# Hybrid attention block with gated merge and top-4 mixture of experts

A Trainium2 kernel in Tile, and a series of changes to it. Each change is traced through the code, then its result is given.

The kernel normalizes and modulates the input, runs two attention branches with gates, merges them, and then routes 512 tokens to 32 experts with four experts per token. Most large products split each operand into a `float32r` high part and a remainder and add three PE matmuls in PSUM, while ACT, DVE and POOL evacuate, split and scale. For each expert, one-hot matmuls turn token ranks into up to 128 row indices, POOL gathers those rows of `h2d` into one of two `xg` buffers, and the scaled result is scatter-added into `out2`. Weight blocks stream through nine recycled SBUF places, and a `tc.If` block handles experts that receive more than 128 tokens. Tiles of one tag share a fixed number of slots, and the generated semaphores order tracked reads and writes that conflict, while two PE instructions on one tile get queue order only.

## The inputs

The reference program's inputs, by name, type and shape:

~~~text
x: float32 [1, 512, 1024]
c: float32 [1, 1024]
ctx: float32 [1, 256, 1024]
c_ctx: float32 [1024]
w_ada: float32 [1, 1024, 6144]
b_ada: float32 [1, 6144]
norm_attn: float32 [1, 1024]
w_in: float32 [1, 1024, 4352]
q_norm_a: float32 [1, 64]
k_norm_a: float32 [1, 64]
q_norm_b: float32 [1, 64]
k_norm_b: float32 [1, 64]
lambda_q1: float32 [1, 64]
lambda_k1: float32 [1, 64]
lambda_q2: float32 [1, 64]
lambda_k2: float32 [1, 64]
subln_b: float32 [1, 128]
w_oa: float32 [1, 512, 1024]
w_ob: float32 [1, 512, 1024]
w_out: float32 [1, 1024, 1024]
norm_mlp: float32 [1, 1024]
router_w: float32 [1, 1024, 32]
router_b: float32 [1, 32]
w_gate: float32 [1, 32, 1024, 1024]
b_gate: float32 [1, 32, 1024]
w_up: float32 [1, 32, 1024, 1024]
b_up: float32 [1, 32, 1024]
w_down: float32 [1, 32, 1024, 1024]
b_down: float32 [1, 32, 1024]
~~~

## The kernel

This version passes the check below. Parts that the changes do not touch are left out, as marked.

~~~python
import math
from contextlib import ExitStack
import concourse.bass as bass
import concourse.tile as tile
from concourse import mybir
from concourse._compat import with_exitstack
FT = mybir.dt.float32
FR = mybir.dt.float32r
BF = mybir.dt.bfloat16
I32 = mybir.dt.int32
AF = mybir.ActivationFunctionType
OP = mybir.AluOpType
AX = mybir.AxisListType.X
PSUM = bass.MemoryType.PSUM
DRAM = bass.MemoryType.DRAM
T, TC, D, E = 512, 256, 1024, 32
NK = D // 128
HD = 64
EPS, SUBLN_EPS = 1e-6, 1e-5
LAM_INIT = 0.2
LIMIT, ALPHA = 7.0, 1.702
G_MAX = LIMIT / (1.0 + math.exp(-ALPHA * LIMIT))
QA, KA, VA, QB, KB, VB, GA, GB = 0, 512, 640, 768, 1280, 1792, 2304, 3328
# ... lines 24 to 29 left out
):
    nc = tc.nc
    PE, ACT, DVE, POOL, SP = nc.tensor, nc.scalar, nc.vector, nc.gpsimd, nc.sync
# ... lines 33 to 35 left out
    dram = ctx.enter_context(tc.tile_pool(name="dram", bufs=1, space=DRAM))
    h2d = dram.tile([T, D], FT, name="h2d")
    const = ctx.enter_context(tc.tile_pool(name="const", bufs=1))
    def open_pool(name, side=None, space=None, stack=None):
        s = stack if stack is not None else ctx
        kw = {}
        if side:
            kw["side"] = side
        if space:
            kw["space"] = space
        return s.enter_context(tc.tile_pool(name=name, bufs=1, **kw))
    def mm(o, l, r, start, stop):
        PE.matmul(o, l, r, start=start, stop=stop)
    def rep(ap, n):
        return ap[:, None, :].to_broadcast([ap.shape[0], n, ap.shape[1]])
    def col(ap, n):
        return ap[:, :, None].to_broadcast([ap.shape[0], ap.shape[1], n])
    marks = const.tile([128, 2, 128], FT, name="marks")
    SP.dma_start(marks, marks_in.rearrange("p (a q) -> p a q", a=2))
    ident = marks[:, 0]
    identr = const.tile([128, 128], FR, name="identr")
    DVE.tensor_copy(identr, ident)
    before = const.tile([128, 128], BF, name="before")
    DVE.tensor_copy(before, marks[:, 1])
    ones_b = const.tile([128, 128], BF, name="ones_b")
    DVE.memset(ones_b, 1.0)
    ones_f = const.tile([128, 128], FT, name="ones_f")
    DVE.memset(ones_f, 1.0)
    iota_e = const.tile([128, E], FT, name="iota_e")
    POOL.iota(iota_e, pattern=[[1, E]], base=0, channel_multiplier=0, allow_small_or_imprecise_dtypes=True)
    slots1 = const.tile([128, 128], FT, name="slots1")
    POOL.iota(slots1, pattern=[[1, 128]], base=1, channel_multiplier=0, allow_small_or_imprecise_dtypes=True)
    aux = const.tile([128, 4, 2, E], FT, name="aux")
    POOL.iota(aux[:, :, 0], pattern=[[128, 4], [0, E]], base=-T, channel_multiplier=1,
              allow_small_or_imprecise_dtypes=True)
    rkm = const.tile([128, 4, E], FT, name="rkm")
    Wov = const.tile([128, 4, E], FT, name="Wov")
    ones_e = const.tile([128, E], FT, name="ones_e")
    DVE.memset(ones_e, 1.0)
    cmax = const.tile([128, 1], I32, name="cmax")
    sil = const.tile([128, NK, 2], FT, name="sil")
    gst = ExitStack()
    gv = open_pool("gv", "left", stack=gst)
    wst = ExitStack()
    wp = open_pool("wp", "left", stack=wst)
    acc2 = gv.tile([128, 2, D], FT, name="acc")
    acc = [acc2[:, j] for j in range(2)]
    right = ExitStack()
    base = open_pool("base", "right", stack=right)
    gA = [base.tile([128, 4, T], FT, name=f"g{j}") for j in range(2)]
    yA = base.tile([128, 4, T], FT, name="y")
    rsq = base.tile([128, 4, 16], FT, name="rsq")
    gsub = base.tile([128, 1], FT, name="gsub")
    nlam = base.tile([128, 1], FT, name="nlam")
    cp = open_pool("cp", "right", stack=right)
    cTH = cp.tile([128, NK, TC], FR, name="cH")
    cTL = cp.tile([128, NK, TC], FR, name="cL")
    hst = ExitStack()
    hp = open_pool("hp", "right", stack=hst)
    hTH = hp.tile([128, NK, T], FR, name="hTH")
    hraw = [hp.tile([128, T], FT, name=f"l{k}") for k in range(NK)]
    rst = ExitStack()
    rop = open_pool("rop", "right", stack=rst)
    rope = rop.tile([128, 4, 2, 4, HD], FT, name="rope")
    gains = rop.tile([128, 4, HD], FT, name="gains")
    def load_raw(ap, a, b):
        raw = wp.tile([128, a, b], FT, name="wraw", bufs=3)
        SP.dma_start(raw, ap)
        return raw
    def split_w(raw, sub=None):
        a, b = raw.shape[1], raw.shape[2]
        h = wp.tile([128, a, b], FR, name="wh", bufs=4)
        l = wp.tile([128, a, b], FR, name="wl", bufs=4)
        ACT.copy(h, raw)
        (sub or DVE).tensor_sub(l, raw, h)
        return h, l
    def load_w(ap, a, b, sub=None):
        return split_w(load_raw(ap, a, b), sub)
    def rsqrt(pool, v, y, n, bufs=2):
        t = pool.tile([128, n], FT, name=f"rs_t{n}", bufs=bufs)
        DVE.tensor_scalar(y.bitcast(I32), v.bitcast(I32), 1, None, op0=OP.logical_shift_right)
        DVE.tensor_scalar(y.bitcast(I32), y.bitcast(I32), -1.0, float(0x5F3759DF), op0=OP.mult, op1=OP.add)
        for _ in range(3):
            DVE.scalar_tensor_tensor(t, y, -0.5, y, op0=OP.mult, op1=OP.mult)
            DVE.tensor_mul(t, t, v)
            DVE.scalar_tensor_tensor(y, t, 1.5, y, op0=OP.add, op1=OP.mult)
# ... lines 122 to 124 left out
    cr = sp.tile([41, 128], FT, name="cr")
    SP.dma_start(cr, rows_in)
    chans = sp.tile([128, 8, HD], FT, name="h32", bufs=2)
    ACT.dma_start(chans, chans_in.to_broadcast([128, 8 * HD]).rearrange("p (j d) -> p j d", d=HD))
    rt = sp.tile([128, 2, 4, HD], FT, name="h32", bufs=2)
    ACT.dma_start(rt, rope_in.rearrange("p (a i d) -> p a i d", a=2, i=4))
    DVE.tensor_copy(gains, chans[:, 0:4])
    xin = sp.tile([128, 4, D], FT, name="xin")
    cin = sp.tile([128, 2, D], FT, name="cin")
    p_cols = ps.tile([128, 64], FT, name="pc", bufs=1)
    PE.transpose(p_cols[:, :41], cr, ident[:41, :41])
    cols = sp.tile([128, 41], FT, name="cols")
# ... lines 137 to 143 left out
    sil4 = sp.tile([128, NK, 4], FT, name="sil4")
    DVE.memset(sil4, 0.0)
    silr = sp.tile([128, NK, 4], FR, name="silr")
# ... lines 147 to 150 left out
    ms = sp.tile([128, 8], FT, name="ms")
    rr = sp.tile([128, 8], FT, name="rr")
    def normalized(src, nt, o):
        v, r = ms[:, o:o + nt], rr[:, o:o + nt]
        junk = sp.tile([128, D], FT, name="junk", bufs=1)
        for i in range(nt):
            ACT.activation(junk, src[:, i], AF.Square, scale=1.0 / 32.0, accum_out=v[:, i:i + 1])
        DVE.tensor_scalar(v, v, EPS, None, op0=OP.add)
        rsqrt(sp, v, r, nt)
        for i in range(nt):
            DVE.tensor_scalar(src[:, i], src[:, i], r[:, i:i + 1], None, op0=OP.mult)
    le = sp.tile([128, 2], FT, name="le")
    lp = sp.tile([128, 2, HD], FT, name="lp")
# ... lines 164 to 169 left out
    for j in range(4):
        POOL.tensor_mul(rope[:, j, 0], rt[:, 0], rep(gains[:, j], 4))
        g2 = gains[:, j].rearrange("p (d two) -> p d two", two=2)
        s4 = rt[:, 1].rearrange("p i (d two) -> p i d two", two=2)
        o2 = rope[:, j, 1].rearrange("p i (d two) -> p i d two", two=2)
        for a in range(2):
            POOL.tensor_mul(o2[:, :, :, a], s4[:, :, :, a], rep(g2[:, :, 1 - a], 4))
    def channels(ps, src, nt, k, dst, bufs):
        p = ps.tile([128, 4, 128], FT, name="ptr", bufs=bufs)
        for i in range(nt):
            PE.transpose(p[:, i], src[:, i, k * 128:(k + 1) * 128], ident)
        ACT.copy(dst, p[:, :nt].rearrange("p i t -> p (i t)"))
    p_mod = ps.tile([128, 4, 512], FT, name="pmod")
    p_mc = ps.tile([128, 16, 4], FT, name="pc", bufs=1)
    md = sp.tile([128, 16, 2], FT, name="md")
    def columns(hf):
        modr = sp.tile([4, 2, 512], FT, name="junk", bufs=1)
        for n in (2 * hf, 2 * hf + 1):
            (ACT.copy if n % 2 else DVE.tensor_copy)(modr[:, n % 2], p_mod[0:4, n])
            for j in range(4 * n, 4 * n + 4):
                PE.transpose(p_mc[:, j], modr[:, n % 2, (j % 4) * 128:(j % 4 + 1) * 128], ident[:4, :4])
        js = slice(8 * hf, 8 * hf + 8)
        pairs = p_mc[:, js].rearrange("p j (w a) -> p j w a", a=2)
        DVE.tensor_add(md[:, js], pairs[:, :, :, 0], col(cols[:, 24 + 8 * hf:32 + 8 * hf], 2))
        DVE.tensor_add(md[:, js], md[:, js], pairs[:, :, :, 1])
    for hf in range(2):
        for k in range(NK):
            w = w_ada[k * 128:(k + 1) * 128, hf * D:(hf + 1) * D].rearrange("p (o d) -> p o d", o=1)
            if k % 2:
                raw = sp.tile([128, 1, D], FT, name="araw", bufs=4)
                SP.dma_start(raw, w)
                for n in range(2):
                    mm(p_mod[0:4, 2 * hf + n], sil4[:, k], raw[:, 0, n * 512:(n + 1) * 512], False, k == NK - 1)
            else:
                h, l = load_w(w, 1, D)
                for n in range(2):
                    ns = slice(n * 512, (n + 1) * 512)
                    mm(p_mod[0:4, 2 * hf + n], silr[:, k], h[:, 0, ns], k == 0, False)
                    mm(p_mod[0:4, 2 * hf + n], silr[:, k], l[:, 0, ns], False, False)
            if hf == 0 and k == 1:
# ... lines 210 to 218 left out
    def group_aps(c0, width):
        return [w_in[kc * 256:(kc + 1) * 256, c0:c0 + width].rearrange("(a p) c -> p a c", p=128) for kc in range(4)]
    def load_group(c0, width):
        return [load_w(ap, 2, width) for ap in group_aps(c0, width)]
# ... lines 223 to 226 left out
    Ac = sp.tile([128, NK, 2], FT, name="Ac")
    DVE.scalar_tensor_tensor(Ac, md[:, 8:16], 1.0, col(cols[:, 16:24], 2), op0=OP.add, op1=OP.mult)
    pst.close()
    def modulated(raw, k, w, H, L):
        n = raw.shape[1]
        h = sp.tile([128, 512], FT, name="h32", bufs=2)
        ACT.activation(H, raw, AF.Identity, bias=Bc[:, k, w:w + 1], scale=Ac[:, k, w:w + 1])
        POOL.tensor_scalar(h[:, :n], raw, Ac[:, k, w:w + 1], Bc[:, k, w:w + 1], op0=OP.mult, op1=OP.add)
        DVE.tensor_sub(L(), h[:, :n], H)
    hTL = []
    def low(k):
        hTL.append(hp.tile([128, T], FR, name=f"l{k}"))
        return hTL[k]
    def rows(i, k):
        if i < 4:
            return hTH[:, k, i * 128:(i + 1) * 128], hTL[k][:, i * 128:(i + 1) * 128]
        return cTH[:, k, (i - 4) * 128:(i - 3) * 128], cTL[:, k, (i - 4) * 128:(i - 3) * 128]
    def product3(p, h, l, wh, wl, first, last):
        mm(p, h, wh, first, False)
        mm(p, h, wl, False, False)
        mm(p, l, wh, False, last)
    def product3g(p, wh, wl, h, l, first, last):
        mm(p, wh, h, first, False)
        mm(p, wl, h, False, False)
        mm(p, wh, l, False, last)
    late = []
    def flush(n=0):
        while len(late) > n:
            late.pop(0)()
    def row_product(p, ws, width, i, ks):
        for k in ks:
            wh, wl = ws[k // 2][0][:, k % 2], ws[k // 2][1][:, k % 2]
            h, l = rows(i, k)
            product3(p[:, :width], h, l, wh, wl, k == 0, k == NK - 1)
    def project(ps, ws, width, tiles, done, lag=1, then=None):
        out = None
        for i in tiles:
            p = ps.tile([128, 512], FT, name="pp", bufs=6)
            row_product(p, ws, width, i, range(NK))
            if i == tiles[-1] and then:
                out = then()
            late.append(done(i, p))
            flush(lag)
        return out
    def qk_post(pp, p, nh, j, i, is_q, bufs=2):
        n = nh * HD
        src = p[:, :n]
        sq = pp.tile([128, 512], FT, name="sq", bufs=bufs)
        ACT.activation(sq[:, :n], src, AF.Square, scale=0.125)
        v = pp.tile([128, nh], FT, name=f"v{nh}", bufs=2)
        DVE.reduce_sum(v, sq[:, :n].rearrange("p (h d) -> p h d", d=HD), axis=AX)
        DVE.tensor_scalar(v, v, EPS, None, op0=OP.add)
        r = pp.tile([128, nh], FT, name=f"y{nh}", bufs=2)
        rsqrt(pp, v, r, nh)
        s3 = src.rearrange("p (h d) -> p h d", d=HD)
        o = pp.tile([128, 512], FT, name="qr", bufs=2)
# ... lines 283 to 293 left out
        S = rope[:, j, 1, i].rearrange("p (d two) -> p d two", two=2)
# ... lines 295 to 299 left out
    def split2(dst, src):
        ACT.copy(dst[:, :, 0], src)
        POOL.tensor_sub(dst[:, :, 1], src, dst[:, :, 0])
    def heads_transposed(ps, src, dst, i):
        for hh in range(2):
            pt = ps.tile([128, 4, 128], FR, name="ptr", bufs=2)
            for h in range(4):
                PE.transpose(pt[:, h], src[:, 4 * hh + h].rearrange("p a d -> p (a d)"), identr)
            ACT.copy(dst[:, 4 * hh:4 * hh + 4, i * 128:(i + 1) * 128], pt)
    pj = ExitStack()
    ps = open_pool("psA", space=PSUM, stack=pj)
    p_kva = [ps.tile([128, 512], FT, name="pp", bufs=6) for _ in range(6)]
    w_kva = []
    for kc in range(4):
# ... lines 314 to 318 left out
        if kc == 1:
            normalized(cin, 2, 4)
            craw = sp.tile([128, NK, TC], FT, name="xin")
# ... lines 322 to 330 left out
    QTA = [base.tile([128, 4, T], FR, name=f"g{2 + j}") for j in range(2)]
    KHA = ap_.tile([128, 2, T + TC], FR, name="KHA")
    KLA = ap_.tile([128, 2, T + TC], FR, name="KLA")
    VAs = ap_.tile([128, 6, 2, 128], FR, name="VAs")
    pp = open_pool("pp", "right", stack=pj)
    def qa_done(i, p):
        o = qk_post(pp, p, 8, 0, i, True)
        q2 = pp.tile([128, 8, 2, HD], FR, name="q2", bufs=2)
        split2(q2, o)
        def pe():
            for hh in range(2):
                pt = ps.tile([128, 4, 128], FR, name="ptr", bufs=2)
                for h in range(4):
                    PE.transpose(pt[:, h], q2[:, 4 * hh + h].rearrange("p a d -> p (a d)"), identr)
                ACT.copy(QTA[hh][:, :, i * 128:(i + 1) * 128], pt)
        return pe
    def kva_done(i, p):
# ... lines 348 to 352 left out
        k2 = pp.tile([128, 2, 2, 2, HD], FR, name="k2", bufs=4)
        ACT.copy(k2[:, 0], o4)
        POOL.tensor_sub(k2[:, 1], o4, k2[:, 0])
        def pe():
            pt = ps.tile([128, 2, 2, 128], FR, name="ptr", bufs=2)
            for hl in range(2):
                for h in range(2):
                    PE.transpose(pt[:, hl, h], k2[:, hl, h].rearrange("p a d -> p (a d)"), identr)
            ACT.copy(KHA[:, :, i * 128:(i + 1) * 128], pt[:, 0])
            ACT.copy(KLA[:, :, i * 128:(i + 1) * 128], pt[:, 1])
# ... lines 363 to 366 left out
    for i in range(4):
        p = ps.tile([128, 512], FT, name="pp", bufs=6)
# ... lines 369 to 374 left out
    def gate_raws(c0, m):
        return load_raw(w_in[:, c0 + m * 128:c0 + (m + 1) * 128].rearrange("(k p) c -> p k c", p=128), NK, 128)
# ... lines 377 to 389 left out
    fill = gates(lambda m: ps.tile([128, T], FT, name="pp", bufs=6) if m == 0 else ps.tile([128, T], FT, name="pg", bufs=1),
# ... lines 391 to 398 left out
    def scores(ps, tp, q_of, kh, kl, rs, P, sm):
        S = ps.tile([128, 768], FT, name="S", bufs=2, padded_shape=[128, 1024])
        for n0, n1 in ((0, 512), (512, 768)):
            mm(S[:, n0:n1], q_of[0], kh[:, n0:n1], True, False)
            mm(S[:, n0:n1], q_of[1], kl[:, n0:n1], False, True)
        mx = tp.tile([128, 1], FT, name="mx", bufs=4)
        DVE.reduce_max(mx, S, axis=AX)
        nb = tp.tile([128, 1], FT, name="nb", bufs=4)
        DVE.tensor_scalar(nb, mx, rs, -1.0, op0=OP.mult, op1=OP.mult)
        ACT.activation(P, S, AF.Exp, bias=nb, scale=rs, accum_out=sm)
    def p_transposed(ps, Ps, kp):
        pt = ps.tile([128, 2, 256], FT, name="pt", bufs=2)
        for a in range(2):
            for qi in range(2):
                kt = 2 * kp + a
                PE.transpose(pt[:, a, qi * 128:(qi + 1) * 128], Ps[qi][:, kt * 128:(kt + 1) * 128], ident)
        return pt
    class UnitA:
        def __init__(self, qp, h):
            self.qp, self.h, self.kv, self.P, self.t = qp, h, h // 4, [], []
        def scores(self, qi):
            i, h = self.qp * 2 + qi, self.h
            P = tp.tile([128, 768], FT, name="P", bufs=6)
            sm = tp.tile([128, 1], FT, name="sm", bufs=4)
            qT = QTA[h // 4][:, h % 4, i * 128:(i + 1) * 128]
            scores(ps, tp, (qT, qT), KHA[:, self.kv], KLA[:, self.kv], rsq[:, i, h:h + 1], P, sm)
            r = tp.tile([128, 1], FT, name="r", bufs=4)
            DVE.reciprocal(r, sm)
            ACT.activation(P, P, AF.Copy, scale=r)
            self.P.append(P)
        def transpose(self, kp):
            pt = p_transposed(ps, self.P, kp)
            H = tp.tile([128, 2, 256], FR, name="ptH", bufs=3)
            L = tp.tile([128, 2, 256], FR, name="ptL", bufs=3)
            ACT.copy(H, pt)
            DVE.tensor_sub(L, pt, H)
            self.t.append((H, L))
        def values(self, kp):
            if kp == 0:
                self.yp = ps.tile([128, 256], FT, name="yp", bufs=1, padded_shape=[128, 512])
            H, L = self.t[kp]
            for a in range(2):
                kt = 2 * kp + a
                mm(self.yp, VAs[:, kt, self.kv], H[:, a], kt == 0, False)
                mm(self.yp, VAs[:, kt, self.kv], L[:, a], False, kt == 5)
        def end(self):
            tmp = tp.tile([64, 256], FT, name="ytmp", bufs=2)
            ACT.copy(tmp, self.yp[64:128])
            o = (self.h % 2) * 64
            DVE.tensor_add(yA[o:o + 64, self.h // 2, self.qp * 256:(self.qp + 1) * 256], self.yp[0:64], tmp)
# ... lines 449 to 473 left out
    KTB = bp.tile([128, 8, T + TC], FR, name="KTB")
    VBt = bp.tile([128, 6, 512], FT, name="VBt")
# ... lines 476 to 478 left out
    def kb_done(i, p):
        o = qk_post(pp, p, 8, 3, i, False, 1)
        k2 = pp.tile([128, 8, 2, HD], FR, name="q2", bufs=2)
        split2(k2, o)
        return lambda: heads_transposed(ps, k2, KTB, i)
    def vb_done(i, p):
        ACT.copy(VBt[:, i], p)
        return lambda: None
    def qb_done(i, p):
        o = qk_post(pp, p, 8, 2, i, True, 1)
        POOL.tensor_copy(QBt[:, i], o.rearrange("p h d -> p (h d)"))
        return lambda: None
    w = project(ps, load_group(KB, 512), 512, range(6), kb_done, then=lambda: load_group(VB, 512))
    w = project(ps, w, 512, range(6), vb_done, then=lambda: load_group(QB, 512))
    QBt = cp.tile([128, 4, 512], FT, name="cH")
    project(ps, w, 512, range(4), qb_done)
    flush()
    gB = [base.tile([128, 4, T], FT, name=f"g{2 + j}") for j in range(2)]
    fill = gates(lambda m: ps.tile([128, T], FT, name="pp", bufs=6), GB, gB, DVE)
# ... lines 498 to 501 left out
    def ada_begin(a, j):
        POOL.memset(a, 0.0)
        SP.dma_start(a[0:1], b_ada[:, (2 + j) * D:(3 + j) * D])
    def ada_rest(a, j, k):
        raw = load_raw(w_ada[k * 128:(k + 1) * 128, (2 + j) * D:(3 + j) * D].rearrange("p (o d) -> p o d", o=1), 1, D)
        DVE.scalar_tensor_tensor(a, raw[:, 0], sil[:, k, 0:1], a, op0=OP.mult, op1=OP.add)
    def ada_end(ps, a, scale):
        p = ps.tile([128, D], FT, name="py", bufs=1)
        for n in range(2):
            ns = slice(n * 512, (n + 1) * 512)
            mm(p[:, ns], ones_f, a[:, ns], True, True)
            ACT.activation(a[:, ns], p[:, ns], AF.Copy, scale=scale)
# ... lines 514 to 524 left out
    def out_raw(w, m2):
        return load_raw(w[:, m2 * 256:(m2 + 1) * 256].rearrange("(k p) c -> p k c", p=128), 4, 256)
# ... lines 527 to 541 left out
    acc.append(ac.tile([128, D], FT, name="ac"))
# ... lines 543 to 546 left out
    yAH = tp.tile([128, 4, T], FR, name="yAH")
    yAL = tp.tile([128, 4, T], FR, name="yAL")
    s1 = tp.tile([128, 16], FT, name="s1")
    yv = ps.tile([128, 512], FT, name="yv", bufs=1)
    yp, pv = yv[:, 0:256], yv[:, 256:272]
    def queries(u):
        h, i0 = u.h, 2 * u.qp
        q4 = QBt[:, i0:i0 + 2, h * 128:(h + 1) * 128].rearrange("p i (m d) -> p m i d", m=2)
        qds = [tp.tile([128, 2, 2, 2, HD], FR, name=f"qd{hl}", bufs=1) for hl in range(2)]
# ... lines 556 to 559 left out
        def pe():
            u.q = []
            for hl in range(2):
                QT = tp.tile([128, 2, 256], FR, name=f"qt{hl}", bufs=2)
                pq = ps.tile([128, 4, 128], FR, name="pt", bufs=2)
                for j in range(4):
                    PE.transpose(pq[:, j], qds[hl][:, j // 2, j % 2].rearrange("p a d -> p (a d)"), identr)
                ACT.copy(QT.rearrange("p m t -> p (m t)"), pq.rearrange("p i t -> p (i t)"))
                u.q.append(QT)
        return pe
    class UnitB:
        def __init__(self, h, qp):
            self.h, self.qp, self.P, self.t, self.pm = h, qp, [], [], []
        def scores(self, qi, m):
            i, h = self.qp * 2 + qi, self.h
            P = tp.tile([128, 768], FT, name="P", bufs=5)
            if m == 0:
                self.pm, self.sm = [], tp.tile([128, 1], FT, name="sm", bufs=4)
# ... lines 578 to 581 left out
            scores(ps, tp, (self.q[0][:, m, sl], self.q[1][:, m, sl]), kt, kt, rsq[:, i, rcol:rcol + 1], P,
                   self.sm if m else sums)
            self.pm.append(P)
            if m:
                r = tp.tile([128, 1], FT, name="r2", bufs=4)
# ... lines 587 to 590 left out
        def transpose(self, kp):
            pt = p_transposed(ps, self.P, kp)
            F = tp.tile([128, 2, 256], FT, name="ptF", bufs=3)
            ACT.copy(F, pt)
            self.t.append(F)
        def values(self, kp):
            for a in range(2):
                kt = 2 * kp + a
                mm(yp, VBt[:, kt, self.h * 128:(self.h + 1) * 128], self.t[kp][:, a], kt == 0, kt == 5)
        def end(self):
            h, qp = self.h, self.qp
            if qp == 0:
                yBt[h] = tp.tile([128, T], FT, name="yB", bufs=1)
            ACT.copy(yBt[h][:, qp * 256:(qp + 1) * 256], yp)
            sq = tp.tile([128, 256], FT, name="sqB", bufs=1)
            ACT.activation(sq, yp, AF.Square)
            def pe():
                for qi in range(2):
                    i = qp * 2 + qi
                    mm(pv[:, 4 * h + i:4 * h + i + 1], sq[:, qi * 128:(qi + 1) * 128], ones_f[:, 0:1], True, True)
                if qp:
                    subln(h)
            late.append(pe)
    yBt = {}
    def subln(h):
        hs = slice(4 * h, 4 * h + 4)
        v = tp.tile([128, 4], FT, name="v4", bufs=2)
        t = tp.tile([128, 4], FT, name="t4", bufs=2)
# ... lines 619 to 621 left out
        def pe():
            p = ps.tile([128, T], FT, name="pt", bufs=2)
            for i in range(4):
                mm(p[:, i * 128:(i + 1) * 128], t[:, i:i + 1].to_broadcast([128, 128]), ident, True, True)
            y = yBt[h]
            DVE.scalar_tensor_tensor(y, y, gsub, p, op0=OP.mult, op1=OP.mult)
            ACT.copy(yBH[:, h], y)
            DVE.tensor_sub(yBL[:, h], y, yBH[:, h])
        late.append(pe)
    def merge_a(m, p):
        g = gA[m // 4][:, m % 4]
        DVE.scalar_tensor_tensor(g, g, 1.0, p, op0=OP.add, op1=OP.mult)
    units = [UnitB(h, qp) for h in range(4) for qp in range(2)]
    q_first = queries(units[0])
    for k in range(4):
        ACT.copy(yAH[:, k], yA[:, k])
        POOL.tensor_sub(yAL[:, k], yA[:, k], yAH[:, k])
    fill = out_products(lambda m: ps.tile([128, T], FT, name="pg", bufs=1), w_oa, yAH, yAL, merge_a, POOL)
    q_first()
    yBH = cp.tile([128, 4, T], FR, name="cL")
    yBL = base.tile([128, 4, T], FR, name="y")
    prev = None
    n_ada = 0
    for j, u in enumerate(units + [None]):
        if u:
            u.scores(0, 0)
            u.scores(0, 1)
            ada_rest(acc[2], 2, j)
        flush()
        next(fill, None)
# ... lines 652 to 678 left out
    def merge_b(m, p):
# ... lines 680 to 682 left out
        if m % 4 == 3:
            j = m // 4
            h = base.tile([128, 4, T], FR, name=f"g{j}")
            l = base.tile([128, 4, T], FR, name="g2") if j else cp.tile([128, 4, T], FR, name="cH")
            for k in range(4):
                ACT.copy(h[:, k], gB[j][:, k])
                DVE.tensor_sub(l[:, k], gB[j][:, k], h[:, k])
            mTH.append(h)
            mTL.append(l)
    for _ in out_products(lambda m: ps.tile([128, 768], FT, name="S", bufs=2, padded_shape=[128, 1024])[:, :T],
# ... lines 693 to 696 left out
    ex, f1 = ExitStack(), ExitStack()
    rp = open_pool("rp", "right", stack=right)
    fp = open_pool("fp", "right", stack=f1)
    ps = open_pool("psM", space=PSUM, stack=ex)
    x1 = fp.tile([128, 4, D], FT, name="x1")
    gm_bc = rp.tile([128, D], FT, name="gm")
    for i in range(4):
        POOL.dma_start(x1[:, i], x2[i * 128:(i + 1) * 128])
    ga_bc, sh_bc, sc_bc = acc
    nm = fp.tile([128, D], FT, name="nm")
    POOL.dma_start(nm, norm_mlp.to_broadcast([128, D]))
    rw = fp.tile([128, NK, E], FT, name="rw")
    POOL.dma_start(rw, router_w[0].rearrange("(k p) e -> p k e", p=128))
    rb = fp.tile([128, E], FT, name="rb")
    POOL.dma_start(rb, router_b.to_broadcast([128, E]))
    ada_begin(gm_bc, 3)
    bias = rp.tile([64, 3, D], FR, name="bias")
    sel = rp.tile([64, E], FR, name="sel")
    DVE.tensor_copy(sel[0:32], identr[0:32, 0:32])
    DVE.tensor_copy(sel[32:64], identr[32:64, 32:64])
    def expert_bias(j, b):
        braw = fp.tile([32, D], FT, name="hT", bufs=1)
        POOL.dma_start(braw, b[0])
        if j == 1:
            DVE.tensor_scalar(braw, braw, 1.0, None, op0=OP.add)
        ACT.copy(bias[0:32, j], braw)
        DVE.tensor_sub(bias[32:64, j], braw, bias[0:32, j])
    def routed(i):
        xi = x1[:, i]
        ms = fp.tile([128, 1], FT, name="ms2", bufs=2)
        r = fp.tile([128, 1], FT, name="r1", bufs=2)
        h2 = fp.tile([128, D], FT, name="h2", bufs=2)
        DVE.scalar_tensor_tensor(ms, sqs[:, i, 0:1], EPS, sqs[:, i, 1:2], op0=OP.add, op1=OP.add)
        rsqrt(fp, ms, r, 1)
        DVE.scalar_tensor_tensor(h2, xi, r, sc_bc, op0=OP.mult, op1=OP.mult)
        DVE.tensor_add(h2, h2, sh_bc)
        (ACT if i == 3 else POOL).dma_start(h2d[i * 128:(i + 1) * 128], h2)
        POOL.dma_start(out2[i * 128:(i + 1) * 128], xi)
        lg = fp.tile([128, E], FT, name="lg", bufs=2)
        mk = fp.tile([128, E], FT, name="mk", bufs=2)
        m8 = fp.tile([128, 8], FT, name="m8", bufs=2)
        hT = fp.tile([128, NK, 128], FT, name="hT", bufs=1)
        def transposes():
            pt = ps.tile([128, NK, 128], FT, name="pt", bufs=1)
            for k in range(NK):
                PE.transpose(pt[:, k], h2[:, k * 128:(k + 1) * 128], ident)
            ACT.copy(hT, pt)
        def logits():
            py = ps.tile([128, D], FT, name="py", bufs=1)
            pl = py[:, 0:E]
            for k in range(NK):
                mm(pl, hT[:, k], rw[:, k], k == 0, k == NK - 1)
            DVE.tensor_add(lg, pl, rb)
            DVE.max(m8, lg)
            gt = fp.tile([128, E], FT, name="gt", bufs=2)
            eq = fp.tile([128, E], FT, name="eq", bufs=2)
            need = fp.tile([128, 1], FT, name="need", bufs=2)
            DVE.tensor_scalar(gt, lg, m8[:, 3:4], None, op0=OP.is_gt)
            DVE.tensor_scalar(eq, lg, m8[:, 3:4], None, op0=OP.is_equal)
            DVE.reduce_sum(need, gt, axis=AX)
            DVE.tensor_scalar(need, need, -1.0, 4.0, op0=OP.mult, op1=OP.add)
            sc = fp.tile([128, E], FT, name="scn", bufs=2)
            DVE.tensor_tensor_scan(sc, ones_e, eq, 0.0, op0=OP.mult, op1=OP.add)
            DVE.scalar_tensor_tensor(eq, sc, need, eq, op0=OP.is_le, op1=OP.mult)
            mkb = const.tile([128, E], BF, name="mkb", bufs=4)
# ... lines 762 to 764 left out
        def ranks():
            pr = ps.tile([128, D], FT, name="py", bufs=1)[:, 512:512 + E]
            mm(pr, before, masks[i], True, i == 0)
            for j in range(i):
                mm(pr, ones_b, masks[j], False, j == i - 1)
            nv = fp.tile([128, 1], FT, name="nv", bufs=2)
            DVE.tensor_scalar(nv, m8[:, 0:1], -1.0, None, op0=OP.mult)
            ex = fp.tile([128, E], FT, name="ex", bufs=2)
            ACT.activation(ex, lg, AF.Exp, bias=nv)
            DVE.tensor_mul(ex, ex, mk)
            sm = fp.tile([128, 1], FT, name="sme", bufs=2)
            DVE.reduce_sum(sm, ex, axis=AX)
            DVE.reciprocal(sm, sm)
            W = aux[:, i, 1]
            DVE.tensor_scalar(W, ex, sm, None, op0=OP.mult)
            DVE.scalar_tensor_tensor(rkm[:, i], pr, 1.0, mk, op0=OP.add, op1=OP.mult)
            DVE.scalar_tensor_tensor(Wov[:, i], rkm[:, i], 128.5, W, op0=OP.is_gt, op1=OP.mult)
        return transposes, logits, ranks
    def out_group(n):
        return [load_w(w_out[kc * 256:(kc + 1) * 256, n * 512:(n + 1) * 512].rearrange("(a p) c -> p a c", p=128), 2, 512)
                for kc in range(4)]
    masks, stages = [], []
    sqs = fp.tile([128, 4, 2], FT, name="sqs")
    ws = out_group(0)
    for n in range(2):
        ns = slice(n * 512, (n + 1) * 512)
        for i in range(4):
            p = ps.tile([128, D], FT, name=("pg", "pu")[i % 2], bufs=1)[:, ns]
            for k in range(NK):
                wh, wl = ws[k // 2][0][:, k % 2], ws[k // 2][1][:, k % 2]
                h, l = (t[k // 4][:, k % 4, i * 128:(i + 1) * 128] for t in (mTH, mTL))
                product3(p, h, l, wh, wl, k == 0, k == NK - 1)
            if n == 0 and i == 0:
                ada_end(ps, acc[0], 0.5)
                ada_end(ps, acc[1], 1.0)
                ada_end(ps, acc[2], 1.0)
                DVE.scalar_tensor_tensor(sc_bc, sc_bc, 1.0, nm, op0=OP.add, op1=OP.mult)
            if n and i == 1:
                ada_end(ps, gm_bc, 1.0)
            if n == 0 and i == 3:
                ws = out_group(1)
            t = fp.tile([128, 512], FT, name="xt", bufs=2)
# ... lines 807 to 809 left out
            if n:
                stages.append(routed(i))
                for back, s in ((1, 0), (2, 1), (2, 2)):
                    if i >= back:
                        stages[i - back][s]()
            else:
                for k in (2 * i, 2 * i + 1):
                    ada_rest(gm_bc, 3, k)
                if i:
                    expert_bias(i - 1, (b_gate, b_up, b_down)[i - 1])
    wst.close()
    xp = open_pool("xp", "left", stack=ex)
    order = []
    for e in range(E):
# ... lines 824 to 828 left out
    places = [(rp, "raw0"), (base, "y"), (cp, "cL"), (base, "g3"), (base, "g0"), (base, "g1"), (cp, "cH"), (base, "g2"),
              (gv, "acc")]
    ready = []
    at_block = [0]
    def ahead(n):
        while len(ready) < n and at_block[0] < len(order):
            w, e, cs = order[at_block[0]]
            pool, tag = places[at_block[0] % len(places)]
            raw = pool.tile([128, 2, D], FT, name=tag)
            SP.dma_start(raw, w[e, cs * 256:(cs + 1) * 256].rearrange("(a p) f -> p a f", p=128))
            wh = xp.tile([128, 2, D], FR, name="wh", bufs=4)
            ACT.copy(wh, raw)
            wl = xp.tile([128, 2, D], FR, name="wl", bufs=3)
            (DVE if at_block[0] > 2 else POOL).tensor_sub(wl, raw, wh)
            ready.append((wh, wl))
            at_block[0] += 1
    place, xg = {}, []
    for b in range(2):
        t = xp.tile([128, D], FT, name=f"xg{b}")
        POOL.memset(t, 0.0)
        xg.append(t)
    with tc.high_priority(300):
        stages[2][1]()
        stages[2][2]()
        stages[3][0]()
        stages[3][1]()
        stages[3][2]()
    def one_hot(e):
        oh = xp.tile([128, 4, 128], FT, name="oh", bufs=1)
        for i in range(4):
            (POOL if e else DVE).tensor_scalar(oh[:, i], slots1, rkm[:, i, e:e + 1], None, op0=OP.is_equal)
        return oh
    def placed(e, oh):
        pi = ps.tile([128, NK, 128], FT, name="pt", bufs=1)[:, 0, 0:2]
        for i in range(4):
            mm(pi, oh[:, i], aux[:, i, :, e], i == 0, i == 3)
        ix = xp.tile([128, 1], I32, name="ix", bufs=4)
        w = xp.tile([128, 1], FT, name="wsl", bufs=4)
        DVE.tensor_scalar(ix, pi[:, 0:1], float(T), None, op0=OP.add)
        DVE.tensor_copy(w, pi[:, 1:2])
        place[e] = ix, w
    def gathered(e):
        POOL.indirect_dma_start(
            out=xg[e % 2], out_offset=None, in_=h2d,
            in_offset=bass.IndirectOffsetOnAxis(ap=place[e][0][:, 0:1], axis=0), bounds_check=T - 1, oob_is_err=False)
    placed(0, one_hot(0))
    gathered(0)
    placed(1, one_hot(1))
    ahead(2)
    f1.close()
    ep = open_pool("ep", "right", stack=ex)
    def product(p, H, L):
        for cs in range(4):
            ahead(1)
            wh, wl = ready.pop(0)
            for a in range(2):
                k = 2 * cs + a
                for lhs, rhs in ((H, wh), (L, wh), (H, wl)):
                    for n in range(2):
                        ns = slice(n * 512, (n + 1) * 512)
                        mm(p[:, ns], lhs[:, k], rhs[:, a, ns], False, k == NK - 1 and rhs is wl)
            ahead(2)
    def transposed(src):
        pt = ps.tile([128, NK, 128], FT, name="pt", bufs=1)
        for k in range(NK):
            PE.transpose(pt[:, k], src[:, k * 128:(k + 1) * 128], ident)
        H = ep.tile([128, NK, 128], FR, name="tH", bufs=3)
        L = ep.tile([128, NK, 128], FR, name="tL", bufs=3)
        ACT.copy(H, pt)
        DVE.tensor_sub(L, pt, H)
        return H, L
    def biased(p, e, j):
        for n in range(2):
            ns = slice(n * 512, (n + 1) * 512)
            mm(p[:, ns], sel[:, e:e + 1].to_broadcast([64, 128]), bias[:, j, ns], True, False)
    def down(e, act):
        H, L = act
        py = ps.tile([128, D], FT, name="py", bufs=1)
        biased(py, e, 2)
        product(py, H, L)
        y = ep.tile([128, D], FT, name="ya", bufs=2)
        DVE.scalar_tensor_tensor(y, py, place[e][1], gm_bc, op0=OP.mult, op1=OP.mult)
        POOL.indirect_dma_start(
            out=out2, out_offset=bass.IndirectOffsetOnAxis(ap=place[e][0][:, 0:1], axis=0),
            in_=y, in_offset=None, bounds_check=T - 1, oob_is_err=False, compute_op=OP.add)
    XT = transposed(xg[0])
    prev = None
    for e in range(E):
        H, L = XT
        if e + 1 < E:
            gathered(e + 1)
        if e + 2 < E:
            oh = one_hot(e + 2)
        pg = ps.tile([128, D], FT, name="pg", bufs=1)
        biased(pg, e, 0)
        product(pg, H, L)
        if e + 2 < E:
            placed(e + 2, oh)
        g = ep.tile([128, D], FT, name="g", bufs=1)
# ... lines 928 to 930 left out
        if e + 1 < E:
            XT = transposed(xg[(e + 1) % 2])
        pu = ps.tile([128, D], FT, name="pu", bufs=1)
        biased(pu, e, 1)
        product(pu, H, L)
        u = ep.tile([128, D], FT, name="u", bufs=1)
# ... lines 937 to 939 left out
        if e == 0:
            pr = ps.tile([128, NK, 128], FT, name="pt", bufs=1)[:, 0, 0:E]
            for j in range(4):
                mm(pr, ones_b, masks[j], j == 0, j == 3)
            cm = ep.tile([128, 1], FT, name="cm")
            DVE.reduce_max(cm, pr, axis=AX)
            DVE.tensor_copy(cmax, cm)
    down(E - 1, prev)
    gm_last = gv.tile([128, 2, D], FT, name="acc")[:, 0]
    POOL.tensor_copy(gm_last, gm_bc)
# ... lines 950 to 952 left out
    with tc.If(count > 128):
# ... lines 954 to 956 left out
        xT = vp.tile([128, NK, T], FT, name="xT")
        acc = vp.tile([128, 4, D], FT, name="accv")
        POOL.memset(acc, 0.0)
        now = vp.tile([128, 1], FT, name="now")
        DVE.memset(now, 0.0)
        for i in range(4):
            t = vp.tile([128, D], FT, name="vt", bufs=2)
            SP.dma_start(t, h2d[i * 128:(i + 1) * 128])
            p = ps.tile([128, NK, 128], FT, name="vpt")
            for k in range(NK):
                PE.transpose(p[:, k], t[:, k * 128:(k + 1) * 128], ident)
            ACT.copy(xT[:, :, i * 128:(i + 1) * 128], p)
        with tc.For_i(0, E, 1) as e:
            gw = vp.tile([128, NK, D], FT, name="gw")
            uw = vp.tile([128, NK, D], FT, name="uw")
            dw = vp.tile([128, NK, D], FT, name="dw")
            for wt, w in ((gw, w_gate), (uw, w_up), (dw, w_down)):
                SP.dma_start(wt, w[bass.ds(e, 1)].rearrange("o (k p) f -> p (o k) f", p=128))
            gb = vp.tile([128, 3, D], FT, name="gb")
            for j, b in enumerate((b_gate, b_up, b_down)):
                SP.dma_start(gb[:, j], b[0][bass.ds(e, 1)].to_broadcast([128, D]))
            m = vp.tile([128, E], FT, name="vm")
            DVE.tensor_scalar(m, iota_e, now, None, op0=OP.is_equal)
            DVE.tensor_scalar(now, now, 1.0, None, op0=OP.add)
            for i in range(4):
                wc = vp.tile([128, 1], FT, name="wc", bufs=2)
                wm = vp.tile([128, E], FT, name="wm", bufs=2)
# ... lines 984 to 986 left out
                for j, wt in enumerate((gw, uw)):
                    p = ps.tile([128, D], FT, name=f"vp{j}")
                    for n in range(2):
                        ns = slice(n * 512, (n + 1) * 512)
                        for k in range(NK):
                            mm(p[:, ns], xT[:, k, i * 128:(i + 1) * 128], wt[:, k, ns], k == 0, k == NK - 1)
                    t = vp.tile([128, D], FT, name=f"vg{j}")
                    DVE.tensor_add(t, p, gb[:, j])
# ... lines 995 to 997 left out
                s = vp.tile([128, D], FT, name="vs")
# ... lines 999 to 1002 left out
                p = ps.tile([128, NK, 128], FT, name="vpt")
                for k in range(NK):
                    PE.transpose(p[:, k], u[:, k * 128:(k + 1) * 128], ident)
                aT = vp.tile([128, NK, 128], FT, name="aT")
                ACT.copy(aT, p)
                p = ps.tile([128, D], FT, name="vp0")
                for n in range(2):
                    ns = slice(n * 512, (n + 1) * 512)
                    for k in range(NK):
                        mm(p[:, ns], aT[:, k], dw[:, k, ns], k == 0, k == NK - 1)
                DVE.tensor_add(u, p, gb[:, 2])
                DVE.scalar_tensor_tensor(acc[:, i], u, wc, acc[:, i], op0=OP.mult, op1=OP.add)
        for i in range(4):
            DVE.tensor_mul(acc[:, i], acc[:, i], gm_last)
            POOL.dma_start(out2[i * 128:(i + 1) * 128], acc[:, i], accum_op=OP.add)
        vs.close()
    gst.close()
_INS = ["x", "c", "ctx", "c_ctx", "w_ada", "b_ada", "norm_attn", "w_in", "q_norm_a", "k_norm_a", "q_norm_b",
        "k_norm_b", "lambda_q1", "lambda_k1", "lambda_q2", "lambda_k2", "subln_b", "w_oa", "w_ob", "w_out",
        "norm_mlp", "router_w", "router_b", "w_gate", "b_gate", "w_up", "b_up", "w_down", "b_down"]
_OUTS = [((1, 512, 1024), "float32")]
def _rope_tables():
    import numpy as np
    rows, gw, pairs = 512 // 64, 64, 16
    row = np.repeat(np.arange(rows, dtype=np.float32), gw)
    colm = np.tile(np.arange(gw, dtype=np.float32), rows)
    inv = (np.float32(1.0) / np.float32(10000.0) ** (np.arange(pairs, dtype=np.float32) / np.float32(pairs))).astype(np.float32)
    ang = np.concatenate([row[:, None] * inv, colm[:, None] * inv], axis=-1).astype(np.float32)
    c, s = np.cos(ang), np.sin(ang)
    t = np.stack([np.repeat(c, 2, axis=1), np.stack([-s, s], axis=-1).reshape(rows * gw, 64)])
    return np.ascontiguousarray(t.reshape(2, 4, 128, 64).transpose(2, 0, 1, 3).reshape(128, 512), np.float32)
def kernel(**inputs):
    import numpy as _np
# ... lines 1036 to 1051 left out
    for name, a in feed:
        arrays[f"in_{name}_dram"] = a
        args.append(nc.dram_tensor(f"in_{name}_dram", a.shape, _mybir.dt.from_np(a.dtype), kind="ExternalInput").ap())
    for i, (shape, dtype) in enumerate(_OUTS):
        dt = _mybir.dt.from_np(_np.dtype(dtype))
        args.append(nc.dram_tensor(f"out_{i}_dram", shape, dt, kind="ExternalOutput").ap())
    with _tile.TileContext(nc) as tc:
        tile_hybrid_block(tc, *args)
    r = _run(nc, [arrays], core_ids=[0])
    got = tuple(r.results[0][f"out_{i}_dram"] for i in range(len(_OUTS)))
    return got[0]
~~~

## The check

Each version is built for the chip and then run in the instruction-level simulator with its race detector on. The run must end, and the outputs must be finite and agree with the reference within bounds. A version can fail by a data race (a PSUM bank conflict among them), a semaphore race, a deadlock, NaN or inf, wrong values, a read of memory that it has not written, or a refusal by the build. The simulator fills memory that was never written with NaN and refuses most reads of bytes that still belong to an earlier tile. Tile gives a tile its slot at its first write; tiles of one tag take their slots in the order in which the code first writes them, while other ready work may be reordered; a deadlock over slots is found when the kernel is built.

## Change 1, to the kernel above

~~~diff
--- before.py
+++ after.py
@@ -853,27 +853,23 @@
         stages[3][0]()
         stages[3][1]()
         stages[3][2]()
-    def one_hot(e):
-        oh = xp.tile([128, 4, 128], FT, name="oh", bufs=1)
-        for i in range(4):
-            (POOL if e else DVE).tensor_scalar(oh[:, i], slots1, rkm[:, i, e:e + 1], None, op0=OP.is_equal)
-        return oh
-    def placed(e, oh):
+    def placed(e):
         pi = ps.tile([128, NK, 128], FT, name="pt", bufs=1)[:, 0, 0:2]
         for i in range(4):
-            mm(pi, oh[:, i], aux[:, i, :, e], i == 0, i == 3)
+            oh = xp.tile([128, 128], FT, name="oh", bufs=2)
+            (POOL if e else DVE).tensor_scalar(oh, slots1, rkm[:, i, e:e + 1], None, op0=OP.is_equal)
+            mm(pi, oh, aux[:, i, :, e], i == 0, i == 3)
         ix = xp.tile([128, 1], I32, name="ix", bufs=4)
         w = xp.tile([128, 1], FT, name="wsl", bufs=4)
         DVE.tensor_scalar(ix, pi[:, 0:1], float(T), None, op0=OP.add)
         DVE.tensor_copy(w, pi[:, 1:2])
-        place[e] = ix, w
+        return ix, w
     def gathered(e):
+        place[e] = placed(e)
         POOL.indirect_dma_start(
             out=xg[e % 2], out_offset=None, in_=h2d,
             in_offset=bass.IndirectOffsetOnAxis(ap=place[e][0][:, 0:1], axis=0), bounds_check=T - 1, oob_is_err=False)
-    placed(0, one_hot(0))
     gathered(0)
-    placed(1, one_hot(1))
     ahead(2)
     f1.close()
     ep = open_pool("ep", "right", stack=ex)
@@ -915,15 +911,11 @@
     prev = None
     for e in range(E):
         H, L = XT
-        if e + 1 < E:
-            gathered(e + 1)
-        if e + 2 < E:
-            oh = one_hot(e + 2)
         pg = ps.tile([128, D], FT, name="pg", bufs=1)
         biased(pg, e, 0)
         product(pg, H, L)
-        if e + 2 < E:
-            placed(e + 2, oh)
+        if e + 1 < E:
+            gathered(e + 1)
         g = ep.tile([128, D], FT, name="g", bufs=1)
         ACT.activation(g, pg, AF.Gelu_apprx_sigmoid)
         if prev is not None:
@@ -945,8 +937,6 @@
             DVE.reduce_max(cm, pr, axis=AX)
             DVE.tensor_copy(cmax, cm)
     down(E - 1, prev)
-    gm_last = gv.tile([128, 2, D], FT, name="acc")[:, 0]
-    POOL.tensor_copy(gm_last, gm_bc)
     ex.close()
     right.close()
     count = nc.values_load(cmax[0:1, 0:1], min_val=0, max_val=T)
@@ -1013,7 +1003,7 @@
                 DVE.tensor_add(u, p, gb[:, 2])
                 DVE.scalar_tensor_tensor(acc[:, i], u, wc, acc[:, i], op0=OP.mult, op1=OP.add)
         for i in range(4):
-            DVE.tensor_mul(acc[:, i], acc[:, i], gm_last)
+            DVE.tensor_mul(acc[:, i], acc[:, i], gm_bc)
             POOL.dma_start(out2[i * 128:(i + 1) * 128], acc[:, i], accum_op=OP.add)
         vs.close()
     gst.close()
~~~

The change builds each expert's one-hot in two rotating `oh` tiles inside `placed`, calls `placed` from `gathered` after the gate product, and reads `gm_bc` in the fallback instead of a `gm_last` copy. Two things are to be checked: whether each gather into `xg` lands before `transposed` reads it, and whether `gm_bc` still owns its bytes when the `tc.If` block reads it after `right.close()`.

`gathered(e + 1)` first calls `placed`, whose four matmuls give `ix`; the indirect DMA then reads `ix` and writes `xg[(e + 1) % 2]`. `XT = transposed(xg[(e + 1) % 2])` stands later in the iteration and reads the same tile, so its eight transposes wait for that DMA to complete. This place holds.

`gm_bc` is tile `gm` of `rp`, opened with `stack=right`, so `right.close()` gives up its bytes. On the right stack `base` takes about 40 KiB, `cp` 16 and `rp` 24. The `vp` tiles need at least 164 KiB: `gw`, `uw`, `dw` 96, `xT` and `acc` 32, `gb` 12, and 24 for the 4 KiB tiles. The Trainium skill's page "SBUF — State Buffer" leaves about 208 KiB usable, so from either side `vp` covers `gm`.

A `vp` tile on those bytes waits for `gm` to be released. The release waits for its last reader, `DVE.tensor_mul(acc[:, i], acc[:, i], gm_bc)`. That multiply needs the finished `acc`, which every `vp` tile feeds. The circle closes: the build cannot schedule either side.

Verdict: it deadlocks.

Result: the version deadlocked.

~~~text
DeadlockException: Deadlock detected!
  line 1048, in kernel: with _tile.TileContext(nc) as tc:
~~~

## Change 2, to the kernel above

~~~diff
--- before.py
+++ after.py
@@ -799,8 +799,6 @@
                 ada_end(ps, acc[1], 1.0)
                 ada_end(ps, acc[2], 1.0)
                 DVE.scalar_tensor_tensor(sc_bc, sc_bc, 1.0, nm, op0=OP.add, op1=OP.mult)
-            if n and i == 1:
-                ada_end(ps, gm_bc, 1.0)
             if n == 0 and i == 3:
                 ws = out_group(1)
             t = fp.tile([128, 512], FT, name="xt", bufs=2)
@@ -853,27 +851,23 @@
         stages[3][0]()
         stages[3][1]()
         stages[3][2]()
-    def one_hot(e):
-        oh = xp.tile([128, 4, 128], FT, name="oh", bufs=1)
-        for i in range(4):
-            (POOL if e else DVE).tensor_scalar(oh[:, i], slots1, rkm[:, i, e:e + 1], None, op0=OP.is_equal)
-        return oh
-    def placed(e, oh):
+    def placed(e):
         pi = ps.tile([128, NK, 128], FT, name="pt", bufs=1)[:, 0, 0:2]
         for i in range(4):
-            mm(pi, oh[:, i], aux[:, i, :, e], i == 0, i == 3)
+            oh = xp.tile([128, 128], FT, name="oh", bufs=2)
+            (POOL if e else DVE).tensor_scalar(oh, slots1, rkm[:, i, e:e + 1], None, op0=OP.is_equal)
+            mm(pi, oh, aux[:, i, :, e], i == 0, i == 3)
         ix = xp.tile([128, 1], I32, name="ix", bufs=4)
         w = xp.tile([128, 1], FT, name="wsl", bufs=4)
         DVE.tensor_scalar(ix, pi[:, 0:1], float(T), None, op0=OP.add)
         DVE.tensor_copy(w, pi[:, 1:2])
-        place[e] = ix, w
+        return ix, w
     def gathered(e):
+        place[e] = placed(e)
         POOL.indirect_dma_start(
             out=xg[e % 2], out_offset=None, in_=h2d,
             in_offset=bass.IndirectOffsetOnAxis(ap=place[e][0][:, 0:1], axis=0), bounds_check=T - 1, oob_is_err=False)
-    placed(0, one_hot(0))
     gathered(0)
-    placed(1, one_hot(1))
     ahead(2)
     f1.close()
     ep = open_pool("ep", "right", stack=ex)
@@ -915,15 +909,11 @@
     prev = None
     for e in range(E):
         H, L = XT
-        if e + 1 < E:
-            gathered(e + 1)
-        if e + 2 < E:
-            oh = one_hot(e + 2)
         pg = ps.tile([128, D], FT, name="pg", bufs=1)
         biased(pg, e, 0)
         product(pg, H, L)
-        if e + 2 < E:
-            placed(e + 2, oh)
+        if e + 1 < E:
+            gathered(e + 1)
         g = ep.tile([128, D], FT, name="g", bufs=1)
         ACT.activation(g, pg, AF.Gelu_apprx_sigmoid)
         if prev is not None:
~~~

The change drops the `ada_end` call on `gm_bc`, builds one-hots in two rotating `oh` tiles, and has `gathered` compute the placement after the gate product. Two things are to be checked: whether `gm_bc` holds the sum over all partitions on every partition when `down` reads it, and whether `xg[(e + 1) % 2]` is free of earlier readers when `gathered(e + 1)` fills it.

`ada_begin(gm_bc, 3)` zeroes the tile and loads the bias into partition 0 only. For k = 0 to 7, `ada_rest(gm_bc, 3, k)` adds `raw[:, 0]` times `sil[:, k, 0:1]`, so partition p collects only rows p, p + 128, ..., p + 896 of `w_ada`: eight of 1024. The sum over 128 partitions is formed in `ada_end` by `mm(p[:, ns], ones_f, a[:, ns], True, True)`. The Trainium skill's page "TensorE: Matmul & The Clock Gate" gives a matmul as `lhsT.T @ rhs`, so all-ones weights put the full sum on every partition. The diff deletes the only such call on `gm_bc`.

For e above 0, `xg[(e + 1) % 2]` was last read by `transposed` for expert e - 1, traced before this iteration, and `gathered(e + 1)` waits for those reads. That place holds.

In `down`, `DVE.scalar_tensor_tensor(y, py, place[e][1], gm_bc, op0=OP.mult, op1=OP.mult)` therefore scales slot p by one partition's eight-row partial, with no bias for p above 0. The scatter adds these finite but wrong rows into `out2`.

Verdict: it gives wrong values.

Result: the version gave wrong values.

~~~text
output 0 (1, 512, 1024): relative error 7.448e-01 (under 2e-2 is asked for); farthest at (0, 189, 256): -3.920095205307007 for -31.492477416992188
~~~

## Change 3, to the kernel above

~~~diff
--- before.py
+++ after.py
@@ -78,8 +78,7 @@
     gv = open_pool("gv", "left", stack=gst)
     wst = ExitStack()
     wp = open_pool("wp", "left", stack=wst)
-    acc2 = gv.tile([128, 2, D], FT, name="acc")
-    acc = [acc2[:, j] for j in range(2)]
+    acc = [gv.tile([128, D], FT, name=f"acc{j}") for j in range(2)]
     right = ExitStack()
     base = open_pool("base", "right", stack=right)
     gA = [base.tile([128, 4, T], FT, name=f"g{j}") for j in range(2)]
@@ -699,7 +698,7 @@
     fp = open_pool("fp", "right", stack=f1)
     ps = open_pool("psM", space=PSUM, stack=ex)
     x1 = fp.tile([128, 4, D], FT, name="x1")
-    gm_bc = rp.tile([128, D], FT, name="gm")
+    gm_bc = rp.tile([128, 2, D], FT, name="raw1")[:, 0]
     for i in range(4):
         POOL.dma_start(x1[:, i], x2[i * 128:(i + 1) * 128])
     ga_bc, sh_bc, sc_bc = acc
@@ -730,7 +729,7 @@
         rsqrt(fp, ms, r, 1)
         DVE.scalar_tensor_tensor(h2, xi, r, sc_bc, op0=OP.mult, op1=OP.mult)
         DVE.tensor_add(h2, h2, sh_bc)
-        (ACT if i == 3 else POOL).dma_start(h2d[i * 128:(i + 1) * 128], h2)
+        POOL.dma_start(h2d[i * 128:(i + 1) * 128], h2)
         POOL.dma_start(out2[i * 128:(i + 1) * 128], xi)
         lg = fp.tile([128, E], FT, name="lg", bufs=2)
         mk = fp.tile([128, E], FT, name="mk", bufs=2)
@@ -799,8 +798,6 @@
                 ada_end(ps, acc[1], 1.0)
                 ada_end(ps, acc[2], 1.0)
                 DVE.scalar_tensor_tensor(sc_bc, sc_bc, 1.0, nm, op0=OP.add, op1=OP.mult)
-            if n and i == 1:
-                ada_end(ps, gm_bc, 1.0)
             if n == 0 and i == 3:
                 ws = out_group(1)
             t = fp.tile([128, 512], FT, name="xt", bufs=2)
@@ -826,8 +823,8 @@
             order += [(w_down, e - 1, cs) for cs in range(4)]
         order += [(w_up, e, cs) for cs in range(4)]
     order += [(w_down, E - 1, cs) for cs in range(4)]
-    places = [(rp, "raw0"), (base, "y"), (cp, "cL"), (base, "g3"), (base, "g0"), (base, "g1"), (cp, "cH"), (base, "g2"),
-              (gv, "acc")]
+    places = [(rp, "raw0"), (base, "y"), (cp, "cL"), (base, "g3"), (rp, "raw1"), (base, "g0"), (base, "g1"), (cp, "cH"),
+              (base, "g2")]
     ready = []
     at_block = [0]
     def ahead(n):
@@ -839,7 +836,7 @@
             wh = xp.tile([128, 2, D], FR, name="wh", bufs=4)
             ACT.copy(wh, raw)
             wl = xp.tile([128, 2, D], FR, name="wl", bufs=3)
-            (DVE if at_block[0] > 2 else POOL).tensor_sub(wl, raw, wh)
+            DVE.tensor_sub(wl, raw, wh)
             ready.append((wh, wl))
             at_block[0] += 1
     place, xg = {}, []
@@ -847,34 +844,33 @@
         t = xp.tile([128, D], FT, name=f"xg{b}")
         POOL.memset(t, 0.0)
         xg.append(t)
-    with tc.high_priority(300):
-        stages[2][1]()
-        stages[2][2]()
-        stages[3][0]()
-        stages[3][1]()
-        stages[3][2]()
-    def one_hot(e):
-        oh = xp.tile([128, 4, 128], FT, name="oh", bufs=1)
-        for i in range(4):
-            (POOL if e else DVE).tensor_scalar(oh[:, i], slots1, rkm[:, i, e:e + 1], None, op0=OP.is_equal)
-        return oh
-    def placed(e, oh):
+    stages[3][0]()
+    stages[2][1]()
+    stages[2][2]()
+    stages[3][1]()
+    stages[3][2]()
+    def placed(e):
         pi = ps.tile([128, NK, 128], FT, name="pt", bufs=1)[:, 0, 0:2]
         for i in range(4):
-            mm(pi, oh[:, i], aux[:, i, :, e], i == 0, i == 3)
+            oh = xp.tile([128, 128], FT, name="oh", bufs=2)
+            POOL.tensor_scalar(oh, slots1, rkm[:, i, e:e + 1], None, op0=OP.is_equal)
+            mm(pi, oh, aux[:, i, :, e], i == 0, i == 3)
         ix = xp.tile([128, 1], I32, name="ix", bufs=4)
         w = xp.tile([128, 1], FT, name="wsl", bufs=4)
         DVE.tensor_scalar(ix, pi[:, 0:1], float(T), None, op0=OP.add)
         DVE.tensor_copy(w, pi[:, 1:2])
-        place[e] = ix, w
+        return ix, w
     def gathered(e):
+        place[e] = placed(e)
         POOL.indirect_dma_start(
             out=xg[e % 2], out_offset=None, in_=h2d,
             in_offset=bass.IndirectOffsetOnAxis(ap=place[e][0][:, 0:1], axis=0), bounds_check=T - 1, oob_is_err=False)
-    placed(0, one_hot(0))
     gathered(0)
-    placed(1, one_hot(1))
+    ada_end(ps, gm_bc, 1.0)
     ahead(2)
+    gm_last = gv.tile([128, D], FT, name="acc0")
+    ACT.copy(gm_last, gm_bc)
+    gm_bc = gm_last
     f1.close()
     ep = open_pool("ep", "right", stack=ex)
     def product(p, H, L):
@@ -915,15 +911,11 @@
     prev = None
     for e in range(E):
         H, L = XT
-        if e + 1 < E:
-            gathered(e + 1)
-        if e + 2 < E:
-            oh = one_hot(e + 2)
         pg = ps.tile([128, D], FT, name="pg", bufs=1)
         biased(pg, e, 0)
         product(pg, H, L)
-        if e + 2 < E:
-            placed(e + 2, oh)
+        if e + 1 < E:
+            gathered(e + 1)
         g = ep.tile([128, D], FT, name="g", bufs=1)
         ACT.activation(g, pg, AF.Gelu_apprx_sigmoid)
         if prev is not None:
@@ -945,8 +937,6 @@
             DVE.reduce_max(cm, pr, axis=AX)
             DVE.tensor_copy(cmax, cm)
     down(E - 1, prev)
-    gm_last = gv.tile([128, 2, D], FT, name="acc")[:, 0]
-    POOL.tensor_copy(gm_last, gm_bc)
     ex.close()
     right.close()
     count = nc.values_load(cmax[0:1, 0:1], min_val=0, max_val=T)
@@ -1013,7 +1003,7 @@
                 DVE.tensor_add(u, p, gb[:, 2])
                 DVE.scalar_tensor_tensor(acc[:, i], u, wc, acc[:, i], op0=OP.mult, op1=OP.add)
         for i in range(4):
-            DVE.tensor_mul(acc[:, i], acc[:, i], gm_last)
+            DVE.tensor_mul(acc[:, i], acc[:, i], gm_bc)
             POOL.dma_start(out2[i * 128:(i + 1) * 128], acc[:, i], accum_op=OP.add)
         vs.close()
     gst.close()
~~~

The change accumulates `gm_bc` in a `raw1` tile, finishes and copies it into `acc0` after the first gather, runs `stages[3][0]` earlier, and places each expert inside `gathered`. Two things are to be checked: whether single-buffered `hT` serves `stages[2][1]` before `stages[3][0]` overwrites it, and whether `gm_last` takes the finished `gm_bc` before `raw1` passes to a weight block.

At `n` = 1, `i` = 3 the loop runs `stages[2][0]`, so the tile of `routed(2)` holds the one `hT` slot. The copy `ACT.copy(hT, pt)` in `stages[3][0]()` first writes the next `hT` tile and needs that slot. The slot is freed only after every access of the old tile, including the eight `mm(pl, hT[:, k], rw[:, k], k == 0, k == NK - 1)` of `stages[2][1]`, traced one line later. Those matmuls need the old `hT`, `rw` and `py`, nothing from `stages[3][0]`, so they can be scheduled while the copy waits. The old values are read first and no circle forms.

`ada_end(ps, gm_bc, 1.0)` writes the sums back into `raw1`, and `ACT.copy(gm_last, gm_bc)` then reads them. `ahead(2)` before the copy takes places 0 and 1, `raw0` and `y`. Place 4, `raw1`, is first claimed in the first `product` at `cs` = 2, after blocks 2 and 3, so its DMA waits for the copy. Afterwards `down` and the fallback read `acc0` in `gv`, which is absent from `places` and closes last.

Verdict: it passes the check.

Result: the version passed the check.

## Change 4, to the kernel above

~~~diff
--- before.py
+++ after.py
@@ -853,27 +853,23 @@
         stages[3][0]()
         stages[3][1]()
         stages[3][2]()
-    def one_hot(e):
-        oh = xp.tile([128, 4, 128], FT, name="oh", bufs=1)
-        for i in range(4):
-            (POOL if e else DVE).tensor_scalar(oh[:, i], slots1, rkm[:, i, e:e + 1], None, op0=OP.is_equal)
-        return oh
-    def placed(e, oh):
+    def placed(e):
         pi = ps.tile([128, NK, 128], FT, name="pt", bufs=1)[:, 0, 0:2]
         for i in range(4):
-            mm(pi, oh[:, i], aux[:, i, :, e], i == 0, i == 3)
+            oh = xp.tile([128, 128], FT, name="oh", bufs=2)
+            (POOL if e else DVE).tensor_scalar(oh, slots1, rkm[:, i, e:e + 1], None, op0=OP.is_equal)
+            mm(pi, oh, aux[:, i, :, e], i == 0, i == 3)
         ix = xp.tile([128, 1], I32, name="ix", bufs=4)
         w = xp.tile([128, 1], FT, name="wsl", bufs=4)
         DVE.tensor_scalar(ix, pi[:, 0:1], float(T), None, op0=OP.add)
         DVE.tensor_copy(w, pi[:, 1:2])
-        place[e] = ix, w
+        return ix, w
     def gathered(e):
+        place[e] = placed(e)
         POOL.indirect_dma_start(
             out=xg[e % 2], out_offset=None, in_=h2d,
             in_offset=bass.IndirectOffsetOnAxis(ap=place[e][0][:, 0:1], axis=0), bounds_check=T - 1, oob_is_err=False)
-    placed(0, one_hot(0))
     gathered(0)
-    placed(1, one_hot(1))
     ahead(2)
     f1.close()
     ep = open_pool("ep", "right", stack=ex)
@@ -915,15 +911,11 @@
     prev = None
     for e in range(E):
         H, L = XT
-        if e + 1 < E:
-            gathered(e + 1)
-        if e + 2 < E:
-            oh = one_hot(e + 2)
         pg = ps.tile([128, D], FT, name="pg", bufs=1)
         biased(pg, e, 0)
         product(pg, H, L)
-        if e + 2 < E:
-            placed(e + 2, oh)
+        if e + 1 < E:
+            gathered(e + 1)
         g = ep.tile([128, D], FT, name="g", bufs=1)
         ACT.activation(g, pg, AF.Gelu_apprx_sigmoid)
         if prev is not None:
~~~

The change replaces the four-part `oh` tile with two rotating tiles inside `placed`, and has `gathered(e + 1)` compute its placement and issue the gather after the gate product. Two things are to be checked: whether each `oh` slot is rewritten only after the matmul that reads it, and whether the gather into `xg[(e + 1) % 2]` completes before `transposed` reads that buffer.

Each `oh` tile is 512 bytes per partition and the tag has two slots, taken at `i` = 0 and 1. The write at `i` = 2 needs the slot of `i` = 0, whose accesses are its `tensor_scalar` and `mm(pi, oh, aux[:, i, :, e], i == 0, i == 3)`. That matmul needs only its own `oh`, `aux` and `pi`, so it never waits for `i` = 2; `i` = 3 follows `i` = 1 likewise. `pi` holds the single `pt` slot until `DVE.tensor_copy(w, pi[:, 1:2])`, so no other `pt` tile breaks the four-matmul group. Each rewrite follows its read.

`gathered(e + 1)` sets `place[e + 1]`, then its DMA reads `ix` and writes `xg[(e + 1) % 2]`. `transposed` reads that tile later in the iteration, so the transposes wait for the DMA's completion, not merely its issue. An empty slot sums to 0 and gets index 512, above `bounds_check=T - 1`; it is skipped and keeps finite bytes, since both buffers start at zero. `ix` and `wsl` have four slots for experts e - 1, e and e + 1. This place holds too.

Verdict: it passes the check.

Result: the version passed the check.

## Change 5, on top of change 3

~~~diff
--- before.py
+++ after.py
@@ -729,7 +729,7 @@
         rsqrt(fp, ms, r, 1)
         DVE.scalar_tensor_tensor(h2, xi, r, sc_bc, op0=OP.mult, op1=OP.mult)
         DVE.tensor_add(h2, h2, sh_bc)
-        POOL.dma_start(h2d[i * 128:(i + 1) * 128], h2)
+        (ACT if i == 3 else POOL).dma_start(h2d[i * 128:(i + 1) * 128], h2)
         POOL.dma_start(out2[i * 128:(i + 1) * 128], xi)
         lg = fp.tile([128, E], FT, name="lg", bufs=2)
         mk = fp.tile([128, E], FT, name="mk", bufs=2)
@@ -836,7 +836,7 @@
             wh = xp.tile([128, 2, D], FR, name="wh", bufs=4)
             ACT.copy(wh, raw)
             wl = xp.tile([128, 2, D], FR, name="wl", bufs=3)
-            DVE.tensor_sub(wl, raw, wh)
+            (DVE if at_block[0] > 2 else POOL).tensor_sub(wl, raw, wh)
             ready.append((wh, wl))
             at_block[0] += 1
     place, xg = {}, []
@@ -844,16 +844,17 @@
         t = xp.tile([128, D], FT, name=f"xg{b}")
         POOL.memset(t, 0.0)
         xg.append(t)
-    stages[3][0]()
-    stages[2][1]()
-    stages[2][2]()
-    stages[3][1]()
-    stages[3][2]()
+    with tc.high_priority(300):
+        stages[2][1]()
+        stages[2][2]()
+        stages[3][0]()
+        stages[3][1]()
+        stages[3][2]()
     def placed(e):
         pi = ps.tile([128, NK, 128], FT, name="pt", bufs=1)[:, 0, 0:2]
         for i in range(4):
             oh = xp.tile([128, 128], FT, name="oh", bufs=2)
-            POOL.tensor_scalar(oh, slots1, rkm[:, i, e:e + 1], None, op0=OP.is_equal)
+            (POOL if e else DVE).tensor_scalar(oh, slots1, rkm[:, i, e:e + 1], None, op0=OP.is_equal)
             mm(pi, oh, aux[:, i, :, e], i == 0, i == 3)
         ix = xp.tile([128, 1], I32, name="ix", bufs=4)
         w = xp.tile([128, 1], FT, name="wsl", bufs=4)
~~~

The change issues the last `h2d` store from ACT, moves the first three `wl` subtractions to POOL and the first one-hot to DVE, and runs the remaining stages in order at high priority. Two things are to be checked: whether the first gather waits for the ACT-issued `h2d` store, and whether the single-buffered `pt`, `py` and `hT` slots can all be granted under `tc.high_priority(300)`.

`h2d` is a tile of the `dram` pool, so its accesses are tracked like those of an SBUF tile. `routed(0)` to `routed(2)` store rows 0 to 383 from POOL, and `routed(3)` stores rows 384 to 511 from ACT. The gather names the whole tile, `in_=h2d`, so it overlaps all four stores. The Trainium skill's page "DMA: Bandwidth & Descriptors" states that a completion semaphore, not a queue, orders two DMAs. The generated wait is on each store's completion, so moving one to ACT leaves the order intact.

`pt`, `py` and `hT` have one slot each. High priority chooses among ready instructions; first writes within a tag keep code order. `stages[2][1]` reads the `hT` of `routed(2)` and frees `py` at `DVE.tensor_add(lg, pl, rb)`. `stages[2][2]` takes `py` and frees it once `rkm[:, i]` is written. `stages[3][0]` then takes `pt` and the freed `hT`, and the last two stages take `py` in turn. `placed(0)` and `ada_end` claim `pt` and `py` afterwards. Every holder's last reader precedes the next claimant and needs nothing from it, so every slot is granted.

Verdict: it passes the check.

Result: the version passed the check.
